# A change to a kernel

A Trainium2 kernel in raw Bass. Each change is traced through the code before it is run; then its result is given, and at the end why.

## The inputs

From the reference program:

~~~python
D_MODEL = 1024
BATCH = 1
SEQ = 1024
DEPTH = 1
DEC_BATCH = 8
DEC_SEQ = 1
PAST_LEN = 2048
PAGE_SIZE = 128
ATT_HEADS = 16
ATT_KV_HEADS = 4
ATT_HEAD_DIM = 64
ATT_GROUP = ATT_HEADS // ATT_KV_HEADS
ATT_WIDTH = ATT_HEADS * ATT_HEAD_DIM
KV_WIDTH = ATT_KV_HEADS * ATT_HEAD_DIM
WINDOW = 128
ATT_BLOCK = WINDOW
N_BUCKETS = 32
MAX_DISTANCE = 128
SSD_HEADS = 16
SSD_HEAD_DIM = 64
SSD_WIDTH = SSD_HEADS * SSD_HEAD_DIM
SSD_GROUPS = 2
SSD_HPG = SSD_HEADS // SSD_GROUPS
D_STATE = 128
CONV_WIDTH = 4
CONV_DIM = SSD_WIDTH + 2 * SSD_GROUPS * D_STATE
SSD_CHUNK = 128
MIX_WIDTH = ATT_WIDTH + SSD_WIDTH
IN_SPLITS = (ATT_WIDTH, KV_WIDTH, KV_WIDTH, SSD_WIDTH, CONV_DIM, SSD_HEADS)
IN_COLS = sum(IN_SPLITS)
N_MEM = 256
MEM_HEADS = 4
MEM_HEAD_DIM = D_MODEL // MEM_HEADS
PEER_HEADS = 8
N_KEYS = 128
N_EXPERTS = N_KEYS * N_KEYS
PEER_TOPK = 16
PEER_QDIM = 256
PEER_HALF = PEER_QDIM // 2
PEER_BLOCK = 128
EPS = 1e-6
kernel_name = 'hymba_swa_ssd_peer_memory_step'
~~~

The reference program's inputs, by name, type and shape:

~~~text
x_prompt: float32 [1, 1024, 1024]
x_sample: float32 [8, 1, 1024]
mem_prompt: float32 [1, 256, 1024]
cache_swa_k: float32 [1, 8, 128, 4, 64]
cache_swa_v: float32 [1, 8, 128, 4, 64]
state_ssm: float32 [1, 8, 16, 64, 128]
state_conv: float32 [1, 8, 3, 1536]
cache_mem_k: float32 [1, 8, 256, 4, 256]
cache_mem_v: float32 [1, 8, 256, 4, 256]
norm_mix_w: float32 [1, 1024]
w_in: float32 [1, 1024, 4112]
attn_sinks: float32 [1, 16]
rel_bias: float32 [32, 16]
attn_norm_w: float32 [1, 1024]
conv_w: float32 [1, 4, 1536]
conv_b: float32 [1, 1536]
dt_bias: float32 [1, 16]
a_log: float32 [1, 16]
d_skip: float32 [1, 16]
ssd_norm_w: float32 [1, 1024]
w_out: float32 [1, 2048, 1024]
norm_mem_w: float32 [1, 1024]
mem_norm_w: float32 [1, 1024]
w_mq: float32 [1, 1024, 1024]
w_mk: float32 [1, 1024, 1024]
w_mv: float32 [1, 1024, 1024]
w_mo: float32 [1, 1024, 1024]
norm_ffn_w: float32 [1, 1024]
peer_wq: float32 [1, 1024, 2048]
peer_keys: float32 [1, 8, 2, 128, 128]
peer_u: float32 [1, 16384, 1024]
peer_v: float32 [1, 16384, 1024]
final_norm_w: float32 [1024]
~~~

## The kernel

This version passes the check below. Parts that the changes do not touch are left out, as marked.

~~~python
from contextlib import ExitStack
import numpy as np
import concourse.bass as bass
from concourse import mybir
F32 = mybir.dt.float32
U32 = mybir.dt.uint32
ALU = mybir.AluOpType
ACT = mybir.ActivationFunctionType
AX = mybir.AxisListType
P = 128
D = 1024
DB = D // P
SEQ = 1024
TILES = SEQ // P
DEC = 8
TOKENS = SEQ + DEC
HEADS, KV, HD = 16, 4, 64
# ... lines 18 to 20 left out
SSD_HEADS, SSD_G, STATE = 16, 2, 128
# ... lines 22 to 34 left out
BANK = 512
class Event:
    def __init__(self, sem, per=1, unit=1):
        self.sem, self.per, self.unit = sem, per, unit
    def last(self, turn):
        return (turn * self.per + 1) * self.unit
    def this(self, turn, k=1):
        return (turn * self.per + 1 + k) * self.unit
# ... lines 43 to 49 left out
        self.full = {b: sem(f"{stage}_bank{b}_full") for b in count}
        self.free = {b: sem(f"{stage}_bank{b}_free") for b in count}
# ... lines 52 to 59 left out
class Stage:
# ... lines 61 to 64 left out
    def buffer(self, name, shape, dt=F32):
        return self.scope.enter_context(self.nc.sbuf_tensor(name, shape, dt))
# ... lines 67 to 69 left out
    def event(self, name, per=1, unit=1):
        return Event(self.semaphore(name), per, unit)
# ... lines 72 to 82 left out
def attention_prompt(nc, io, psum, shared, w_qkv, w_zx):
    ident, bias, sinks, gain = shared["ident"], shared["bias"], shared["sinks"], shared["gain_mix"]
    with Stage(nc) as stage:
        sb, sem, event = stage.buffer, stage.semaphore, stage.event
        x = sb("att_x", [P, D])
        junk = sb("att_junk", [P, D])
        ms = sb("att_ms", [P, 1])
        rstd = sb("att_rstd", [P, 1])
        half = sb("att_half", [P, 1])
        part = sb("att_part", [P, 1])
        hT = sb("att_hT", [P, DB, P])
# ... lines 94 to 97 left out
        turned = sb("att_turned", [P, HEADS, 2 * P])
# ... lines 99 to 125 left out
        x_in = event("att_x_in", 1, 16)
        x_seen = event("att_x_seen", 2)
# ... lines 128 to 133 stand in the diff
        qT_ready = event("att_qT_ready")
        kT_ready, v_ready = event("att_kT_ready"), event("att_v_ready")
        scored = event("att_scored")
        ntop_ready = event("att_ntop_ready", KV)
# ... lines 138 to 141 left out
        o_ready = event("att_o_ready")
        oms_ready = event("att_oms_ready")
        orstd_ready = event("att_orstd_ready")
        out_ready = event("att_out_ready")
        stored = event("att_stored", 1, 16)
# ... lines 147 to 154 left out
        table_loads = [
# ... lines 156 to 158 left out
            (shared["head_mask"][:], io["head_mask"]), (shared["tri"][:], io["tri"]), (shared["far"][:], io["far"]),
# ... lines 160 to 162 left out
        def _(sp):
            def load(t):
                sp.wait_ge(x_seen.sem, x_seen.last(t))
                sp.dma_start(x[:], io["x_prompt"][bass.ds(t * P, P), :]).then_inc(x_in.sem, 16)
# ... lines 167 to 174 stand in the diff
            for dst, src in rows_loads:
                sp.dma_start(dst, src).then_inc(rows_in, 16)
            for dst, src in table_loads:
                sp.dma_start(dst, src).then_inc(tables_in, 16)
# ... lines 179 to 182 left out
            sp.dma_start(io["bias_line"], line).then_inc(line_stored, 16)
# ... lines 184 to 202 stand in the diff
            def begin(name, t):
# ... lines 204 to 206 left out
            def turned(name, t, blocks):
                out, full = begin(name, t)
                for j, block_in in enumerate(blocks):
                    ins = nc.tensor.transpose(out[:, j * P:(j + 1) * P], block_in, ident[:])
                ins.then_inc(full, 1)
            def rows(u):
                pe.wait_ge(x_in.sem, x_in.this(u))
                for h in range(2):
                    turned(f"xT{h}", u, [x[:, (4 * h + j) * P:(4 * h + j + 1) * P] for j in range(4)])
                pe.drain()
                pe.sem_inc(x_seen.sem, 1)
            def project(c, part, u, first_use=False):
                if first_use and part == 0:
                    pe.wait_ge(w_in[c], 16)
                if c == 0 and part == 0:
                    pe.wait_ge(hT_ready.sem, hT_ready.this(u, 2))
# ... lines 223 to 336 left out
        def _(act):
            def squares(u):
                act.wait_ge(x_in.sem, x_in.this(u))
                nc.scalar.activation(junk[:], x[:], ACT.Square, accum_out=ms[:])
                act.drain()
                act.sem_inc(ms_ready.sem, 1)
                act.sem_inc(x_seen.sem, 1)
# ... lines 344 to 386 left out
            def turn(t, u, v, first=False):
# ... lines 388 to 397 left out
                act.wait_ge(o_ready.sem, o_ready.this(t))
# ... lines 399 to 414 left out
        def _(pool):
            def factor(src, dst, ready, done, t):
                pool.wait_ge(ready.sem, ready.this(t))
                nc.gpsimd.tensor_tensor(src[:], src[:], part[:], ALU.mult)
# ... lines 419 to 424 stand in the diff
            nc.gpsimd.memset(half[:], -0.5)
            nc.gpsimd.memset(part[:], 1.0 / D)
            pool.drain()
            pool.sem_inc(rstd_ready.sem, 1)
            pool.sem_inc(orstd_ready.sem, 1)
            factor(ms, rstd, ms_ready, rstd_ready, 0)
            pool.wait_ge(kv_ready.sem, kv_ready.this(0))
            factor(ms, rstd, ms_ready, rstd_ready, 1)
            with pool.Fori(0, TILES - 2) as t:
                pool.wait_ge(kv_ready.sem, kv_ready.this(t + 1))
                factor(ms, rstd, ms_ready, rstd_ready, t + 2)
                factor(oms, orstd, oms_ready, orstd_ready, t)
            for t in range(TILES - 2, TILES):
                factor(oms, orstd, oms_ready, orstd_ready, t)
        @block.vector
        def _(dve):
            def full(name, t):
                f, bank, src = fill(name)
                dve.wait_ge(f.full[bank], f.at(name, t))
# ... lines 444 to 455 stand in the diff
                nc.vector.tensor_scalar(kv[:], src[:], rstd[:], None, ALU.mult).then_inc(free, 1)
                dve.drain()
                dve.sem_inc(kv_ready.sem, 1)
            def next_keys(u, first=False):
                dve.wait_ge(scored.sem, scored.last(u))
# ... lines 461 to 466 left out
                dve.sem_inc(kT_ready.sem, 1)
            def next_values(u, first=False):
                dve.wait_ge(mixed.sem, mixed.last(u))
# ... lines 470 to 474 left out
                dve.sem_inc(v_ready.sem, 1)
# ... lines 476 to 504 left out
            def scaled(t):
# ... lines 506 to 509 left out
                dve.sem_inc(out_ready.sem, 1)
            def turn(t, u, v, first=False):
# ... lines 512 to 525 left out
                if v is not None:
                    rows(v)
                outputs(t, 3)
                dve.drain()
# ... lines 530 to 536 stand in the diff
            dve.wait_ge(rows_turned, 1)
            nc.vector.tensor_copy(shared["gains"][:], psum[7][:, 0:5 * DB].rearrange("p (i b) -> p i b", b=DB))
            nc.vector.tensor_copy(shared["conv"][:], psum[7][:, P:P + (CONV + 1) * CB].rearrange("p (i b) -> p i b", b=CB))
            dve.drain()
            rows(0)
# ... lines 542 to 559 left out
def attention_sample(nc, io, psum, shared, w_qkv):
    ident, sink, gain = shared["ident"], shared["sink_col"], shared["gain_mix"]
    KEYS = WINDOW + 1
    with Stage(nc) as stage:
        sb, sem = stage.buffer, stage.semaphore
        x = sb("sat_x", [DEC, D])
        junk = sb("sat_junk", [DEC, D])
        ms = sb("sat_ms", [DEC, 1])
        rstd = sb("sat_rstd", [DEC, 1])
        half = sb("sat_half", [DEC, 1])
        hT = sb("sat_hT", [P, DB, DEC])
# ... lines 571 to 587 left out
        x_in, cache_in, copied = sem("sat_x_in"), sem("sat_cache_in"), sem("sat_copied")
        x_turned, ms_ready, rstd_ready = sem("sat_x_turned"), sem("sat_ms_ready"), sem("sat_rstd_ready")
        hT_ready, projected, q_ready, kv_ready = sem("sat_hT_ready"), sem("sat_projected"), sem("sat_q_ready"), sem("sat_kv_ready")
        qk_turned, q_heads_ready, k_newT_ready = sem("sat_qk_turned"), sem("sat_q_heads_ready"), sem("sat_k_newT_ready")
        cache_turned, kT_ready, scored = sem("sat_cache_turned"), sem("sat_kT_ready"), sem("sat_scored")
        shifted, esum, p_ready, p_turned = sem("sat_shifted"), sem("sat_esum"), sem("sat_p_ready"), sem("sat_p_turned")
        pT_ready, valued, o_heads_ready, o_in = sem("sat_pT_ready"), sem("sat_valued"), sem("sat_o_heads_ready"), sem("sat_o_in")
        oms_ready, orstd_ready, out_ready = sem("sat_oms_ready"), sem("sat_orstd_ready"), sem("sat_out_ready")
        stored = sem("sat_stored")
# ... lines 597 to 686 left out
        def _(dve):
# ... lines 688 to 744 left out
            nc.vector.tensor_reduce(o_heads[:], wide[:].rearrange("p b g d -> p b d g"), AX.X, ALU.add).then_inc(o_heads_ready, 1)
# ... lines 746 to 758 stand in the diff
        xbc = sb("ssd_xbc", [P, CONV_DIM])
# ... lines 760 to 762 left out
        dt_raw, dt_neg, dt_exp, dt_u, dt_err, dt, decay = (sb("ssd_" + n, [P, NH]) for n in
# ... lines 764 to 782 left out
            return ap.rearrange("p (h d) -> p h d", d=HD)
# ... lines 784 to 790 stand in the diff
            ("yd0", 7), ("G2", 5), ("G3", 6), ("yd1", 4), ("st0", 5), ("st1", 6)])
        def fill(name):
# ... lines 793 to 802 stand in the diff
        taps_done = event("ssd_taps_done", 2)
        cv_ready, cv_used = event("ssd_cv_ready"), event("ssd_cv_used")
        decays_over, xskip_ready = event("ssd_decays_over"), event("ssd_xskip_ready")
        dt_raw_ready, dt_exp_ready, dt_u_ready, dt_log_ready, decay_ready = (
            event("ssd_" + n) for n in ("dt_raw_ready", "dt_exp_ready", "dt_u_ready", "dt_log_ready", "decay_ready"))
        sums_ready, esums_ready = event("ssd_sums_ready"), event("ssd_esums_ready")
        xs_ready, xdt_ready, xend_ready = event("ssd_xs_ready"), event("ssd_xdt_ready"), event("ssd_xend_ready")
        dec_ready, scan_ready, scanned = event("ssd_dec_ready", 4), event("ssd_scan_ready", 4), event("ssd_scanned", 4)
        y_gated, out_ready = event("ssd_y_gated"), event("ssd_out_ready")
        state_ready = event("ssd_state_ready")
        stored = event("ssd_stored", 1, 16)
# ... lines 814 to 816 left out
        def begin_taps(engine, chunk):
            engine.wait_ge(xbcT_ready.sem, xbcT_ready.this(chunk))
            engine.wait_ge(cv_used.sem, cv_used.last(chunk))
# ... lines 820 to 827 left out
        def end_taps(eng, engine, lo, hi):
            n, c, x = hi - lo, cv[:, lo:hi, :], xbcT[:, lo:hi, :]
            eng.tensor_tensor(c, c, conv[:, CONV, lo:hi, None].broadcast_to([P, n, P]), ALU.add)
            eng.tensor_copy(x[:, :, 0:CONV - 1], x[:, :, P:P + CONV - 1])
            engine.drain()
            engine.sem_inc(taps_done.sem, 1)
        block = stage.block()
# ... lines 835 to 856 stand in the diff
            sp.dma_start(io["p_ssm"].rearrange("(j q) n -> q j n", q=P), y[:].rearrange("p (j n) -> p j n", j=DB)).then_inc(tail_out, 16)
# ... lines 858 to 860 left out
        def _(pe):
# ... lines 862 to 865 left out
            def turned(name, t, blocks):
                out, full = begin(name, t)
# ... lines 868 to 879 stand in the diff
                out, full = begin(name, u)
                for b in range(DB):
                    ins = nc.tensor.matmul(out[:, 0:n], hT[:, b, :], w_zx[:, b, col:col + n], start=(b == 0), stop=(b == DB - 1))
                ins.then_inc(full, 1)
            def channels(u):
                pe.wait_ge(xbc_ready.sem, xbc_ready.this(u, 2))
                for n in range(3):
                    turned(f"cT{n}", u, [xbc[:, (4 * n + j) * P:(4 * n + j + 1) * P] for j in range(4)])
            def summed(u):
                pe.wait_ge(decay_ready.sem, decay_ready.this(u))
                out, full = begin("sums", u)
                nc.tensor.matmul(out[:, 0:NH], tri[:], decay[:], start=True, stop=True)
                nc.tensor.matmul(out[:, NH:2 * NH], ones[:], decay[:], start=True, stop=True).then_inc(full, 1)
            def tokens(t):
                pe.wait_ge(cv_ready.sem, cv_ready.this(t))
# ... lines 895 to 908 left out
            def decays(t, n):
                out, full = begin(f"G{n}", t)
                nc.tensor.matmul(out[:].rearrange("p (h l) -> p h l", h=4), ident[:],
                                 far[:, None, :].broadcast_to([P, 4, P]), start=True, stop=False)
                for j in range(4):
                    ins = nc.tensor.matmul(out[:, j * P:(j + 1) * P], decay[:, 4 * n + j:4 * n + j + 1].broadcast_to([P, P]), tri[:],
                                           start=False, stop=(j == 3))
                ins.then_inc(full, 1)
                if n == 3:
                    pe.drain()
                    pe.sem_inc(decays_over.sem, 1)
            def scan(t, n):
                if n == 0:
                    pe.wait_ge(xdt_ready.sem, xdt_ready.this(t))
# ... lines 923 to 931 left out
                pe.sem_inc(scanned.sem, 1)
                if n % 2:
                    pe.sem_inc(f.full[bank], 1)
            def grown(t):
                pe.wait_ge(xend_ready.sem, xend_ready.this(t))
                for g in range(SSD_G):
                    out, full = begin(f"st{g}", t)
# ... lines 939 to 955 stand in the diff
                    decays(t, 1)
                if front:
                    channels(u)
                if back:
                    scan(t, 0)
                    decays(t, 2)
# ... lines 962 to 969 left out
                if front:
                    project("z1", u)
                    pe.drain()
                    pe.sem_inc(projected.sem, 1)
# ... lines 974 to 980 stand in the diff
            with pe.Fori(0, TILES - 1) as t:
# ... lines 982 to 984 left out
            for h in range(2):
                pe.wait_ge(back_fills.free[4 + h], TILES * back_fills.count[4 + h] + 1)
                for j in range(4):
                    ins = nc.tensor.transpose(psum[4 + h][:, j * P:(j + 1) * P], state[:, (4 * h + j) * P:(4 * h + j + 1) * P], ident[:])
                ins.then_inc(state_turned, 1)
        @block.scalar
        def _(act):
            def take(name, t, dst, func=ACT.Copy, **how):
# ... lines 993 to 1004 stand in the diff
                act.drain()
                act.sem_inc(cv_ready.sem, 1)
            def tokens(t):
                for h in range(2):
                    take(f"xs{h}", t, xs[:, h * BANK:(h + 1) * BANK])
# ... lines 1010 to 1016 stand in the diff
            def channels(u):
                act.wait_ge(taps_done.sem, taps_done.last(u))
# ... lines 1019 to 1024 left out
                act.sem_inc(xbcT_ready.sem, 1)
            def softplus_exp(u):
                act.wait_ge(dt_raw_ready.sem, dt_raw_ready.this(u))
                nc.scalar.activation(dt_exp[:], dt_neg[:], ACT.Exp)
                act.drain()
                act.sem_inc(dt_exp_ready.sem, 1)
            def softplus_log(u):
                act.wait_ge(dt_u_ready.sem, dt_u_ready.this(u))
                nc.scalar.activation(dt_neg[:], dt_u[:], ACT.Ln)
                act.drain()
                act.sem_inc(dt_log_ready.sem, 1)
            def decays(t, n):
                act.wait_ge(scanned.sem, scanned.this(t, n - 1) if n >= 2 else scanned.last(t))
                f, bank, src = fill(f"G{n}")
                act.wait_ge(f.full[bank], f.at(f"G{n}", t))
                for j in range(4):
                    nc.scalar.activation(dec[:, n % 2, j, :], src[:, j * P:(j + 1) * P], ACT.Exp,
                                         bias=nsum[:, 4 * n + j:4 * n + j + 1])
                act.drain()
                act.sem_inc(dec_ready.sem, 1)
                act.sem_inc(f.free[bank], 1)
            def gated(t):
# ... lines 1047 to 1049 left out
                act.sem_inc(yms_ready.sem, 1)
            def gates(u):
                act.wait_ge(y_gated.sem, y_gated.last(u))
                for h in range(2):
                    take(f"z{h}", u, zs[:, h * BANK:(h + 1) * BANK], ACT.Silu, scale=rstd[:])
            def summed(u):
                act.wait_ge(sums_ready.sem, sums_ready.this(u))
                nc.scalar.activation(esums[:], sums[:], ACT.Exp)
                nc.scalar.activation(to_end[:], to_end[:], ACT.Exp)
                act.drain()
# ... lines 1060 to 1067 stand in the diff
                    middle(u)
                if back:
                    decays(t, 0)
                if front:
                    softplus_exp(u)
                if back:
                    decays(t, 1)
# ... lines 1075 to 1077 left out
                if back:
                    decays(t, 2)
                    decays(t, 3)
                if front:
                    convolved(u)
                if back:
                    gated(t)
# ... lines 1085 to 1091 stand in the diff
            turn(None, 0)
            with act.Fori(0, TILES - 1) as t:
# ... lines 1094 to 1096 left out
        def _(pool):
            def factor(src, dst, ready, done, t):
                pool.wait_ge(ready.sem, ready.this(t))
                nc.gpsimd.tensor_tensor(src[:], src[:], part[:], ALU.mult)
                pool.drain()
                nc.gpsimd.tensor_scalar(src[:], src[:], EPS, None, ALU.add)
                pool.drain()
                nc.gpsimd.tensor_tensor(dst[:], src[:], half[:], ALU.pow)
# ... lines 1105 to 1112 stand in the diff
                    pool.drain()
                    pool.sem_inc(xskip_ready.sem, 1)
                if u is not None:
# ... lines 1116 to 1119 left out
                if t is not None:
                    factor(yms, yrstd, yms_ready, yrstd_ready, t)
            nc.gpsimd.memset(half[:], -0.5)
# ... lines 1123 to 1129 stand in the diff
            with pool.Fori(0, TILES - 1) as t:
# ... lines 1131 to 1133 left out
        def _(dve):
            def full(name, t):
# ... lines 1136 to 1149 stand in the diff
                dve.drain()
                dve.sem_inc(xdt_ready.sem, 1)
# ... lines 1152 to 1154 left out
                dve.wait_ge(esums_ready.sem, esums_ready.this(t))
                nc.vector.tensor_tensor(by_head(xend[:]), by_head(xdt[:]), per_head(to_end), ALU.mult)
                dve.drain()
                dve.sem_inc(xend_ready.sem, 1)
            def scaled(t):
                dve.wait_ge(stored.sem, stored.last(t))
                dve.wait_ge(yrstd_ready.sem, yrstd_ready.this(t))
                nc.vector.tensor_scalar(out_rows[:], y[:], yrstd[:], None, ALU.mult)
                dve.drain()
                dve.sem_inc(out_ready.sem, 1)
            def begin_y(t):
                for g in range(SSD_G):
                    src, free = full(f"yo{g}", t)
# ... lines 1168 to 1174 stand in the diff
                dve.drain()
                dve.sem_inc(xbc_ready.sem, 1)
                src, free = full("dt", u)
                nc.vector.scalar_tensor_tensor(dt_raw[:], src[:, 0:NH], rstd[:], dt_bias[:], ALU.mult, ALU.add).then_inc(free, 1)
# ... lines 1179 to 1182 left out
                dve.sem_inc(dt_raw_ready.sem, 1)
            def softplus(u):
                dve.wait_ge(dt_exp_ready.sem, dt_exp_ready.this(u))
                nc.vector.tensor_scalar(dt_u[:], dt_exp[:], 1.0, None, ALU.add)
                dve.drain()
                dve.sem_inc(dt_u_ready.sem, 1)
# ... lines 1189 to 1203 left out
            def decays(t, n):
                dve.wait_ge(dec_ready.sem, dec_ready.this(t, n + 1))
                nc.vector.tensor_tensor(dec[:, n % 2], dec[:, n % 2], cb[:, n // 2, None, :].broadcast_to([P, 4, P]), ALU.mult)
                dve.drain()
                dve.sem_inc(scan_ready.sem, 1)
# ... lines 1209 to 1228 left out
            def summed(u):
# ... lines 1230 to 1234 left out
                dve.drain()
# ... lines 1236 to 1243 stand in the diff
                        scaled(t - 1)
# ... lines 1245 to 1247 left out
                if back:
                    decays(t, 0)
                    decays(t, 1)
# ... lines 1251 to 1265 left out
                if back:
# ... lines 1267 to 1270 left out
            dve.wait_ge(rates_ready, 1)
# ... lines 1272 to 1278 stand in the diff
            turn(0, 1, first=True)
            with dve.Fori(1, TILES - 1) as t:
# ... lines 1281 to 1286 left out
def ssd_sample_inputs(nc, io, psum, shared, w_zx):
    ident, gain = shared["ident"], shared["gain_mix"]
    NH = SSD_HEADS
    with Stage(nc) as stage:
        sb, sem = stage.buffer, stage.semaphore
        x, junk, gates = sb("sin_x", [DEC, D]), sb("sin_junk", [DEC, D]), sb("sin_gates", [DEC, D])
        ms, rstd, half = sb("sin_ms", [DEC, 1]), sb("sin_rstd", [DEC, 1]), sb("sin_half", [DEC, 1])
        hT = sb("sin_hT", [P, DB, DEC])
# ... lines 1295 to 1299 left out
        loaded, x_in, x_turned = sem("sin_loaded"), sem("sin_x_in"), sem("sin_x_turned")
        ms_ready, rstd_ready, hT_ready, projected = sem("sin_ms_ready"), sem("sin_rstd_ready"), sem("sin_hT_ready"), sem("sin_projected")
        new_ready, taps_done, cv_ready = sem("sin_new_ready"), sem("sin_taps_done"), sem("sin_cv_ready")
        neg_ready, e_ready, u_ready, log_ready, dt_ready = (sem("sin_" + n) for n in ("neg_ready", "e_ready", "u_ready", "log_ready", "dt_ready"))
        gates_ready, stored = sem("sin_gates_ready"), sem("sin_stored")
# ... lines 1305 to 1399 left out
def memory_kv_and_sample_step(nc, io, psum, shared, mkT, mv, w_out, w_mo, w_out_in):
    ident, gain = shared["ident"], shared["gain_mem"]
    MT = N_MEM // P
    NH = SSD_HEADS
    with Stage(nc) as stage:
        sb, sem = stage.buffer, stage.semaphore
        w_mk, w_mv = w_mo, sb("w_mv", [P, DB, D])
        x, junk = sb("mem_x", [P, MT, D]), sb("mem_junk", [P, D])
        hT = sb("mem_hT", [P, MT, DB, P])
        mk = sb("mem_k", [P, MT, D])
        ms, rstd, half = sb("mem_ms", [P, MT]), sb("mem_rstd", [P, MT]), sb("mem_half", [P, MT])
        x_in, wk_in, wv_in = sem("mem_x_in"), sem("mem_wk_in"), sem("mem_wv_in")
        turned, hT_ready, ms_ready, rstd_ready = sem("mem_turned"), sem("mem_hT_ready"), sem("mem_ms_ready"), sem("mem_rstd_ready")
        projected, k_ready, v_ready, k_turned, stored = (sem("mem_" + n) for n in ("projected", "k_ready", "v_ready", "k_turned", "stored"))
# ... lines 1414 to 1418 left out
        yms, yrstd = sb("step_yms", [DEC, 1]), sb("step_yrstd", [DEC, 1])
        loaded, state_in, rate_ready = sem("step_loaded"), sem("step_state_in"), sem("step_rate_ready")
        drate_ready, dec_ready, state_ready, y_ready = sem("step_drate_ready"), sem("step_dec_ready"), sem("step_state_ready"), sem("step_y_ready")
        state_stored, pairs_stored, y_in, gated, yms_ready, yrstd_ready, out_ready, out_stored = (
            sem("step_" + n) for n in ("state_stored", "pairs_stored", "y_in", "gated", "yms_ready", "yrstd_ready", "out_ready", "out_stored"))
# ... lines 1424 to 1559 left out
    ident = shared["ident"]
    READ = 2
    with Stage(nc) as stage:
        sb, sem, event = stage.buffer, stage.semaphore, stage.event
# ... lines 1564 to 1566 left out
        x1, x2 = sb("read_x1", [P, D]), sb("read_x2", [P, D])
        hT = sb("read_hT", [P, DB, P])
# ... lines 1569 to 1571 left out
        ms, rstd, scale = sb("read_ms", [P, 1]), sb("read_rstd", [P, 1]), sb("read_scale", [P, 1])
# ... lines 1573 to 1575 left out
        xn, gain_ffn = sb("read_xn", [P, D]), sb("read_gain_ffn", [P, D])
# ... lines 1577 to 1586 left out
        mixed_in, x_in = event("read_mixed_in", 1, 16), event("read_x_in", 1, 16)
# ... lines 1588 to 1590 left out
        ms_ready, rstd_ready = event("read_ms_ready"), event("read_rstd_ready")
        hT_ready, qT_ready = event("read_hT_ready"), event("read_qT_ready")
        ntop_ready, p_ready, p_turned, pT_ready, o_ready, oT_ready = (
            event("read_" + n) for n in ("ntop_ready", "p_ready", "p_turned", "pT_ready", "o_ready", "oT_ready"))
        x2_ready, stored = event("read_x2_ready"), event("read_stored", 1, 16)
# ... lines 1596 to 1601 left out
            def rows(t):
                return bass.ds(t * P, P)
# ... lines 1604 to 1608 left out
                sp.dma_start(x[:], io["x_prompt"][rows(t), :]).then_inc(x_in.sem, 16)
            def store_x2(t):
                sp.wait_ge(x2_ready.sem, x2_ready.this(t))
                sp.dma_start(io["x2"][rows(t), :], x2[:]).then_inc(stored.sem, 16)
            def store_xn(t):
                sp.wait_ge(xn_ready.sem, xn_ready.this(t))
                sp.dma_start(io["xn"][rows(t), :], xn[:]).then_inc(xn_stored.sem, 16)
# ... lines 1616 to 1734 left out
            def full(name, t):
                f, bank, src = fill(name)
                act.wait_ge(f.full[bank], f.at(name, t))
                return src, f.free[bank]
# ... lines 1739 to 1789 left out
            def full(name, t):
                f, bank, src = fill(name)
                dve.wait_ge(f.full[bank], f.at(name, t))
                return src, f.free[bank]
# ... lines 1794 to 1860 left out
    ident = shared["ident"]
    ROWS = DEC * MEM_HEADS
    with Stage(nc) as stage:
        sb, sem = stage.buffer, stage.semaphore
        mixed, x, junk, q = sb("rs_mixed", [DEC, 2 * D]), sb("rs_x", [DEC, D]), sb("rs_junk", [DEC, D]), sb("rs_q", [DEC, D])
        mT, hT = sb("rs_mT", [P, 2 * DB, DEC]), sb("rs_hT", [P, DB, DEC])
        ms, rstd, half = sb("rs_ms", [DEC, 1]), sb("rs_rstd", [DEC, 1]), sb("rs_half", [DEC, 1])
# ... lines 1868 to 1874 left out
        xn, gain_ffn = sb("rs_xn", [DEC, D]), sb("rs_gain_ffn", [DEC, D])
# ... lines 1876 to 1881 left out
        loaded, turned, mT_ready, summed, x1_ready = (sem("rs_" + n) for n in ("loaded", "turned", "mT_ready", "summed", "x1_ready"))
        x1_turned, hT_ready, ms_ready, rstd_ready, projected, q_ready = (
            sem("rs_" + n) for n in ("x1_turned", "hT_ready", "ms_ready", "rstd_ready", "projected", "q_ready"))
# ... lines 1885 to 1887 left out
        s_turned, ntop_ready, p_exp, p_ready, p_turned, own_ready = (
            sem("rs_" + n) for n in ("s_turned", "ntop_ready", "p_exp", "p_ready", "p_turned", "own_ready"))
        valued, o_ready, o_turned, oT_ready, read_projected, x2_ready = (
            sem("rs_" + n) for n in ("valued", "o_ready", "o_turned", "oT_ready", "read_projected", "x2_ready"))
        gain_in, blank_ready, ms2_ready, rstd2_ready, xn_ready, stored = (
            sem("rs_" + n) for n in ("gain_in", "blank_ready", "ms2_ready", "rstd2_ready", "xn_ready", "stored"))
# ... lines 1894 to 2060 left out
def expert_mix(nc, io, psum, shared, mkT, mv):
    ident = shared["ident"]
    GT = 2
    N = GT * P
# ... lines 2065 to 2110 left out
        sb, sem = stage.buffer, stage.semaphore
# ... lines 2112 to 2115 left out
        xT = sb("ex_xT", [P, DB, N])
        res, junk = sb("ex_res", [P, D]), sb("ex_junk", [P, BANK])
        gain, gain_ffn = sb("ex_gain", [P, D]), sb("ex_gain_ffn", [P, D])
# ... lines 2119 to 2130 left out
        ms, mean, rstd, minus_half = sb("ex_ms", [P, 2]), sb("ex_mean", [P, 1]), sb("ex_rstd", [P, 1]), sb("ex_minus_half", [P, 2])
# ... lines 2132 to 2136 left out
        hT, rqT = turned_rows[:, 0:DB, :], turned_rows[:, DB:2 * DB, :]
        pT, oT = hT, rqT
        p = sb("pair_p", [P, GT, MEM_HEADS, N_MEM])
        rows = p[:].rearrange("p a h m -> p a (h m)")
        x1 = sb("pair_x1", [P, GT, D])
# ... lines 2142 to 2148 left out
        x_in, res_in = [sem(f"ex_x_in{i}") for i in range(3)], sem("ex_res_in")
        turned, xT_ready = sem("ex_turned"), sem("ex_xT_ready")
# ... lines 2151 to 2157 left out
        summed, ms_ready, mean_ready, rstd_ready, out_ready = (sem("ex_" + n) for n in ("summed", "ms_ready", "mean_ready", "rstd_ready", "out_ready"))
        stored = sem("ex_stored")
# ... lines 2160 to 2165 left out
        x1_ready, x1_turned, hT_ready, rqT_ready = (sem("pair_" + n) for n in ("x1_ready", "x1_turned", "hT_ready", "qT_ready"))
# ... lines 2167 to 2169 left out
        valued, o_ready, o_turned, oT_ready = (sem("pair_" + n) for n in ("valued", "o_ready", "o_turned", "oT_ready"))
# ... lines 2171 to 2202 left out
                sp.dma_start(x_rows[:, tile % 3, :], io["xn"][tile * P:(tile + 1) * P, :]).then_inc(x_in[i], 16)
# ... lines 2204 to 2208 left out
                sp.dma_start(res[:], io["x2"][tile * P:(tile + 1) * P, :]).then_inc(res_in, 16)
# ... lines 2210 to 2228 left out
                    sp.dma_start(x1[:, a, :], io["x_prompt"][tile * P:(tile + 1) * P, :]).then_inc(x1_in, 16)
# ... lines 2230 to 2232 left out
                sp.dma_start(io["x2"][tile * P:(tile + 1) * P, :], x1[:, a, :]).then_inc(x2_stored, 16)
# ... lines 2234 to 2600 left out
            def squares(tile):
                act.wait_ge(summed, tile + 1)
                for c in range(2):
                    nc.scalar.activation(junk[:], res[:, c * BANK:(c + 1) * BANK], ACT.Square, accum_out=ms[:, c:c + 1])
                    act.drain()
                act.sem_inc(ms_ready, 1)
# ... lines 2607 to 2914 left out
def constants():
# ... lines 2916 to 2920 left out
    tri = (s <= l).astype(np.float32)
# ... lines 2922 to 2935 left out
def program(nc, io):
    with ExitStack() as scope:
        def sb(name, shape, dt=F32):
            return scope.enter_context(nc.sbuf_tensor(name, shape, dt))
# ... lines 2940 to 2948 left out
        with ExitStack() as ssd:
            for name in ("tri", "far", "ones"):
                shared[name] = ssd.enter_context(nc.sbuf_tensor(name, [P, P], F32))
            w_zx = ssd.enter_context(nc.sbuf_tensor("w_zx", [P, DB, IN_COLS - 1536], F32))
            with ExitStack() as attention:
                w_qkv = attention.enter_context(nc.sbuf_tensor("w_qkv", [P, DB, 1536], F32))
                with ExitStack() as window:
                    shared["bias"] = window.enter_context(nc.sbuf_tensor("bias", [P, HEADS, 2 * P], F32))
# ... lines 2957 to 2962 left out
        with ExitStack() as memory:
            w_out = memory.enter_context(nc.sbuf_tensor("w_out", [P, 2 * DB, D], F32))
            x1 = memory.enter_context(nc.sbuf_tensor("sample_x1", [DEC, D], F32))
# ... lines 2966 to 2983 left out
_OUTS = {
    "y_prompt": ((SEQ, D), (1, SEQ, D)), "y_sample": ((DEC, D), (DEC, 1, D)),
    "p_swa_k": ((WINDOW, KV * HD), (1, 1, WINDOW, KV, HD)), "p_swa_v": ((WINDOW, KV * HD), (1, 1, WINDOW, KV, HD)),
    "p_ssm": ((SSD_HEADS * HD, STATE), (1, 1, SSD_HEADS, HD, STATE)), "p_conv": ((CONV - 1, CONV_DIM), (1, 1, CONV - 1, CONV_DIM)),
    "p_mem_k": ((N_MEM, D), (1, 1, N_MEM, MEM_HEADS, MEM_HD)), "p_mem_v": ((N_MEM, D), (1, 1, N_MEM, MEM_HEADS, MEM_HD)),
    "s_swa_k": ((DEC, WINDOW, KV * HD), (1, DEC, WINDOW, KV, HD)), "s_swa_v": ((DEC, WINDOW, KV * HD), (1, DEC, WINDOW, KV, HD)),
    "s_ssm": ((DEC * SSD_HEADS, HD, STATE), (1, DEC, SSD_HEADS, HD, STATE)),
    "s_conv": ((DEC, CONV - 1, CONV_DIM), (1, DEC, CONV - 1, CONV_DIM)),
# ... lines 2992 to 2998 stand in the diff
    from concourse.bass_utils import run_bass_kernel_spmd as _run
# ... lines 3000 to 3015 left out
~~~

## The check

Each version is built for the chip and then run in the instruction-level simulator with its race detector on. The run must end, and the outputs must be finite and agree with the reference within bounds. A version can fail by a data race, a semaphore race, a deadlock, NaN or inf, wrong values, a read of memory that it has not written, or a refusal by the build. The simulator fills memory that was never written with NaN and refuses most reads of bytes that still belong to an earlier tile. The race detector takes semaphore waits and drains, with what follows from them, as order. Queue order serves between TensorE's matmuls and transposes, except in the row-tile case below; on another engine it does not order a compute instruction's write after an earlier compute instruction's read, whatever the distance. It also counts as data races, when nothing orders them, two engines on one PSUM bank and 32-partition quadrant, reads included; two matmuls from different row tiles of one tiling mode into one bank and quadrant; and two Pool instructions in which different Q7 cores both read or both write the same 16 partitions, the cores being counted from each operand's start partition. A wait on an engine's compute instruction covers its earlier compute instructions. Most reads of SBUF or PSUM bytes last written under another tensor's name are refused, padding included.

## Change 1, to the kernel above

~~~diff
--- before.py
+++ after.py
@@ -128,6 +128,8 @@
         ms_ready = event("att_ms_ready")
         rstd_ready = event("att_rstd_ready")
         hT_ready = event("att_hT_ready", 2)
+        hT_whole = event("att_hT_whole")
+        hT_stored, rstd_stored = event("att_hT_stored", 1, 16), event("att_rstd_stored", 1, 16)
         projected = event("att_projected")
         q_ready = event("att_q_ready")
         kv_ready = event("att_kv_ready")
@@ -167,8 +169,13 @@
             def store(t):
                 sp.wait_ge(out_ready.sem, out_ready.this(t))
                 sp.dma_start(io["mixed"][bass.ds(t * P, P), 0:D], out_rows[:]).then_inc(stored.sem, 16)
-            sp.sem_inc(x_in.sem, 16)
-            sp.sem_inc(stored.sem, 16)
+            def keep(u):
+                rows = bass.ds(u * P, P)
+                sp.wait_ge(hT_whole.sem, hT_whole.this(u))
+                sp.dma_start(io["hT"][rows, :], hT[:].rearrange("p b t -> p (b t)")).then_inc(hT_stored.sem, 16)
+                sp.dma_start(io["rstd"][rows, :], rstd[:]).then_inc(rstd_stored.sem, 16)
+            for e in (x_in, stored, hT_stored, rstd_stored):
+                sp.sem_inc(e.sem, 16)
             weights = io["w_in"].rearrange("(b p) n -> p b n", p=P)
             sp.dma_start(ident[:], io["ident"]).then_inc(ident_in, 16)
             load(0)
@@ -184,19 +191,24 @@
             sp.wait_ge(line_stored, 16)
             shifted = bass.AP(io["bias_line"].tensor, io["bias_line"].offset, [[1, P], [384, HEADS], [1, 2 * P]])
             sp.dma_start(turned[:], shifted).then_inc(turned_in, 16)
+            keep(0)
             load(1)
+            keep(1)
             load(2)
             sp.dma_start(w_zx[:], weights[:, :, 1536:IN_COLS]).then_inc(zx_in, 16)
+            keep(2)
             with sp.Fori(0, TILES - 3) as t:
                 store(t)
                 load(t + 3)
+                keep(t + 3)
             with sp.Fori(TILES - 3, TILES) as t:
                 store(t)
             sp.wait_ge(kv_ready.sem, kv_ready.this(TILES - 1))
             sp.dma_start(io["p_swa_k"], kv[:, 0:256]).then_inc(tail_out, 16)
             sp.dma_start(io["p_swa_v"], kv[:, 256:512]).then_inc(tail_out, 16)
             sp.wait_ge(tail_out, 32)
-            sp.wait_ge(stored.sem, stored.this(TILES - 1))
+            for e in (stored, hT_stored, rstd_stored):
+                sp.wait_ge(e.sem, e.this(TILES - 1))
             sp.wait_ge(zx_in, 16)
         @block.tensor
         def _(pe):
@@ -419,6 +431,8 @@
                 pool.drain()
                 nc.gpsimd.tensor_scalar(src[:], src[:], EPS, None, ALU.add)
                 pool.drain()
+                if dst is rstd:
+                    pool.wait_ge(rstd_stored.sem, rstd_stored.last(t))
                 nc.gpsimd.tensor_tensor(dst[:], src[:], half[:], ALU.pow)
                 pool.drain()
                 pool.sem_inc(done.sem, 1)
@@ -444,12 +458,14 @@
                 return src, f.free[bank]
             def rows(u):
                 dve.wait_ge(projected.sem, projected.last(u))
+                dve.wait_ge(hT_stored.sem, hT_stored.last(u))
                 for h in range(2):
                     src, free = full(f"xT{h}", u)
                     nc.vector.tensor_tensor(hT[:, 4 * h:4 * h + 4, :], src[:].rearrange("p (b t) -> p b t", b=4),
                                             gain[:, 4 * h:4 * h + 4, None].broadcast_to([P, 4, P]), ALU.mult).then_inc(free, 1)
                     dve.drain()
                     dve.sem_inc(hT_ready.sem, 1)
+                dve.sem_inc(hT_whole.sem, 1)
             def keys_values(u):
                 dve.wait_ge(rstd_ready.sem, rstd_ready.this(u))
                 src, free = full("p2", u)
@@ -530,7 +546,7 @@
                 dve.sem_inc(o_ready.sem, 1)
                 if front:
                     next_values(u)
-            for e in (hT_ready, kv_ready, kT_ready, v_ready, ntop_ready, o_ready, out_ready):
+            for e in (hT_ready, hT_whole, kv_ready, kT_ready, v_ready, ntop_ready, o_ready, out_ready):
                 dve.sem_inc(e.sem, 1)
             nc.vector.memset(out_rows[BUCKETS:BUCKETS + 1, 768:768 + HEADS], FAR).then_inc(far_row, 1)
             nc.vector.memset(shared["ones"][:], 1.0)
@@ -746,13 +762,12 @@
             dve.wait_ge(orstd_ready, 1)
             nc.vector.tensor_scalar(o[:], o[:], rstd[:], None, ALU.mult).then_inc(out_ready, 1)
 def ssd_prompt(nc, io, psum, shared, w_zx):
-    ident, tri, far, ones, gain, conv = (shared[k] for k in ("ident", "tri", "far", "ones", "gain_mix", "conv"))
+    ident, tri, far, ones, conv = (shared[k] for k in ("ident", "tri", "far", "ones", "conv"))
     NH = SSD_HEADS
     with Stage(nc) as stage:
         sb, sem, event = stage.buffer, stage.semaphore, stage.event
-        x = sb("ssd_x", [P, D])
         junk = sb("ssd_junk", [P, D])
-        ms, rstd, yms, yrstd = (sb("ssd_" + n, [P, 1]) for n in ("ms", "rstd", "yms", "yrstd"))
+        rstd, yms, yrstd = (sb("ssd_" + n, [P, 1]) for n in ("rstd", "yms", "yrstd"))
         half, part = sb("ssd_half", [P, 1]), sb("ssd_part", [P, 1])
         hT = sb("ssd_hT", [P, DB, P])
         zs = sb("ssd_zs", [P, D])
@@ -784,7 +799,7 @@
         def per_head(ap, n=NH):
             return ap[:, :, None].broadcast_to([P, n, HD])
         front_fills = Fills(sem, "ssd_front", [
-            ("xT0", 0), ("xT1", 1), ("x0", 2), ("x1", 3), ("x2", 0), ("dt", 1),
+            ("x0", 2), ("x1", 3), ("x2", 0), ("dt", 1),
             ("cT0", 2), ("cT1", 3), ("cT2", 0), ("z0", 1), ("z1", 2), ("sums", 3)])
         back_fills = Fills(sem, "ssd_back", [
             ("xs0", 4), ("xs1", 5), ("bc", 6), ("yo0", 7), ("yo1", 4), ("G0", 5), ("G1", 6),
@@ -793,10 +808,8 @@
             f = front_fills if name in front_fills.place else back_fills
             return f, f.bank(name), psum[f.bank(name)]
         chunks = {"z0": 0, "z1": 512, "x0": 1024, "x1": 1536, "x2": 2048, "dt": 2560}
-        x_in = event("ssd_x_in", 1, 16)
-        x_seen = event("ssd_x_seen", 2)
-        ms_ready, rstd_ready, yms_ready, yrstd_ready = (event("ssd_" + n) for n in ("ms_ready", "rstd_ready", "yms_ready", "yrstd_ready"))
-        hT_ready = event("ssd_hT_ready")
+        hT_in, rstd_in = event("ssd_hT_in", 1, 16), event("ssd_rstd_in", 1, 16)
+        yms_ready, yrstd_ready = event("ssd_yms_ready"), event("ssd_yrstd_ready")
         projected = event("ssd_projected")
         xbc_ready = event("ssd_xbc_ready", 2)
         xbcT_ready = event("ssd_xbcT_ready")
@@ -835,22 +848,24 @@
         @block.sync
         def _(sp):
             def load(t):
-                sp.wait_ge(x_seen.sem, x_seen.last(t))
-                sp.dma_start(x[:], io["x_prompt"][bass.ds(t * P, P), :]).then_inc(x_in.sem, 16)
+                rows = bass.ds(t * P, P)
+                sp.wait_ge(projected.sem, projected.last(t))
+                sp.dma_start(hT[:].rearrange("p b t -> p (b t)"), io["hT"][rows, :]).then_inc(hT_in.sem, 16)
+                sp.dma_start(rstd[:], io["rstd"][rows, :]).then_inc(rstd_in.sem, 16)
             def store(t):
                 sp.wait_ge(out_ready.sem, out_ready.this(t))
                 sp.dma_start(io["mixed"][bass.ds(t * P, P), D:2 * D], out_rows[:]).then_inc(stored.sem, 16)
-            sp.sem_inc(x_in.sem, 16)
-            sp.sem_inc(stored.sem, 16)
+            for e in (hT_in, rstd_in, stored):
+                sp.sem_inc(e.sem, 16)
+            load(0)
             sp.dma_start(rate[:], io["a_log"].broadcast_to([P, NH])).then_inc(loaded, 16)
             sp.dma_start(dt_bias[:], io["dt_bias"].broadcast_to([P, NH])).then_inc(loaded, 16)
             sp.dma_start(skip[:], io["d_skip"].broadcast_to([P, NH])).then_inc(loaded, 16)
-            for t in range(3):
-                load(t)
-            with sp.Fori(0, TILES - 3) as t:
+            load(1)
+            with sp.Fori(0, TILES - 2) as t:
+                load(t + 2)
                 store(t)
-                load(t + 3)
-            with sp.Fori(TILES - 3, TILES) as t:
+            with sp.Fori(TILES - 2, TILES) as t:
                 store(t)
             sp.dma_start(io["p_conv"], xbc[P - CONV + 1:P, :]).then_inc(tail_out, 16)
             sp.wait_ge(state_copied, 2)
@@ -868,12 +883,6 @@
                 for j, block_in in enumerate(blocks):
                     ins = nc.tensor.transpose(out[:, j * P:(j + 1) * P], block_in, ident[:])
                 ins.then_inc(full, 1)
-            def rows(u):
-                pe.wait_ge(x_in.sem, x_in.this(u))
-                for h in range(2):
-                    turned(f"xT{h}", u, [x[:, (4 * h + j) * P:(4 * h + j + 1) * P] for j in range(4)])
-                pe.drain()
-                pe.sem_inc(x_seen.sem, 1)
             def project(name, u):
                 col = chunks[name]
                 n = min(BANK, IN_COLS - 1536 - col)
@@ -939,17 +948,13 @@
                     nc.tensor.matmul(out[:], bm[:, g, :], xend[:, g * BANK:(g + 1) * BANK], start=True, stop=True).then_inc(full, 1)
             def turn(t, u):
                 back, front = t is not None, u is not None
-                if front:
-                    rows(u)
                 if back:
                     tokens(t)
+                    decays(t, 0)
                 if front:
-                    pe.wait_ge(hT_ready.sem, hT_ready.this(u))
+                    pe.wait_ge(hT_in.sem, hT_in.this(u))
                     project("x0", u)
                     project("x1", u)
-                if back:
-                    decays(t, 0)
-                if front:
                     project("x2", u)
                     project("dt", u)
                 if back:
@@ -974,7 +979,7 @@
                     summed(u)
             front_fills.prime(pe)
             back_fills.prime(pe)
-            for e in (x_seen, projected, scanned, cv_used, decays_over):
+            for e in (projected, scanned, cv_used, decays_over):
                 pe.sem_inc(e.sem, 1)
             pe.wait_ge(consts_ready, 1)
             turn(None, 0)
@@ -993,12 +998,6 @@
                 f, bank, src = fill(name)
                 act.wait_ge(f.full[bank], f.at(name, t))
                 nc.scalar.activation(dst, src[:], func, **how).then_inc(f.free[bank], 1)
-            def squares(u):
-                act.wait_ge(x_in.sem, x_in.this(u))
-                nc.scalar.activation(junk[:], x[:], ACT.Square, accum_out=ms[:])
-                act.drain()
-                act.sem_inc(ms_ready.sem, 1)
-                act.sem_inc(x_seen.sem, 1)
             def convolved(u):
                 act.wait_ge(taps_done.sem, taps_done.this(u, 2))
                 nc.scalar.activation(cv[:], cv[:], ACT.Silu)
@@ -1010,7 +1009,7 @@
                 act.drain()
                 act.sem_inc(xs_ready.sem, 1)
             def middle(u):
-                act.wait_ge(rstd_ready.sem, rstd_ready.this(u))
+                act.wait_ge(rstd_in.sem, rstd_in.this(u))
                 take("x1", u, xbc[:, BANK:2 * BANK], scale=rstd[:])
                 act.drain()
                 act.sem_inc(xbc_ready.sem, 1)
@@ -1060,8 +1059,6 @@
                 act.sem_inc(esums_ready.sem, 1)
             def turn(t, u):
                 back, front = t is not None, u is not None
-                if front:
-                    squares(u)
                 if back:
                     tokens(t)
                 if front:
@@ -1085,7 +1082,7 @@
                 if front:
                     gates(u)
                     summed(u)
-            for e in (ms_ready, dt_exp_ready, dt_log_ready, xbcT_ready, esums_ready, cv_ready, xs_ready, dec_ready, yms_ready):
+            for e in (dt_exp_ready, dt_log_ready, xbcT_ready, esums_ready, cv_ready, xs_ready, dec_ready, yms_ready):
                 act.sem_inc(e.sem, 1)
             act.wait_ge(loaded, 48)
             nc.scalar.activation(rate[:], rate[:], ACT.Exp).then_inc(rates_ready, 1)
@@ -1105,8 +1102,6 @@
                 pool.drain()
                 pool.sem_inc(done.sem, 1)
             def turn(t, u):
-                if u is not None:
-                    factor(ms, rstd, ms_ready, rstd_ready, u)
                 if t is not None:
                     pool.wait_ge(xs_ready.sem, xs_ready.this(t))
                     nc.gpsimd.tensor_tensor(by_head(xskip[:]), by_head(xs[:]), per_head(skip), ALU.mult)
@@ -1123,7 +1118,7 @@
             nc.gpsimd.memset(part[:], 1.0 / D)
             nc.gpsimd.memset(xbcT[:, :, 0:CONV - 1], 0.0)
             pool.drain()
-            for e in (rstd_ready, taps_done, xskip_ready, yrstd_ready):
+            for e in (taps_done, xskip_ready, yrstd_ready):
                 pool.sem_inc(e.sem, 1)
             pool.wait_ge(loaded, 48)
             turn(None, 0)
@@ -1136,14 +1131,6 @@
                 f, bank, src = fill(name)
                 dve.wait_ge(f.full[bank], f.at(name, t))
                 return src, f.free[bank]
-            def rows(u):
-                dve.wait_ge(projected.sem, projected.last(u))
-                for h in range(2):
-                    src, free = full(f"xT{h}", u)
-                    nc.vector.tensor_tensor(hT[:, 4 * h:4 * h + 4, :], src[:].rearrange("p (b t) -> p b t", b=4),
-                                            gain[:, 4 * h:4 * h + 4, None].broadcast_to([P, 4, P]), ALU.mult).then_inc(free, 1)
-                dve.drain()
-                dve.sem_inc(hT_ready.sem, 1)
             def tokens(t):
                 dve.wait_ge(xs_ready.sem, xs_ready.this(t))
                 nc.vector.tensor_tensor(by_head(xdt[:]), by_head(xs[:]), per_head(dt), ALU.mult)
@@ -1168,7 +1155,7 @@
                     nc.vector.tensor_tensor(by_head(y[:, g * BANK:(g + 1) * BANK]), by_head(src[:]),
                                             per_head(esums[:, 0, g * SSD_HPG:(g + 1) * SSD_HPG], SSD_HPG), ALU.mult).then_inc(free, 1)
             def middle(u):
-                dve.wait_ge(rstd_ready.sem, rstd_ready.this(u))
+                dve.wait_ge(rstd_in.sem, rstd_in.this(u))
                 for name, at in (("x0", 0), ("x2", 2)):
                     src, free = full(name, u)
                     nc.vector.tensor_scalar(xbc[:, at * BANK:(at + 1) * BANK], src[:], rstd[:], None, ALU.mult).then_inc(free, 1)
@@ -1236,8 +1223,6 @@
                 dve.sem_inc(sums_ready.sem, 1)
             def turn(t, u, first=False):
                 back, front = t is not None, u is not None
-                if front:
-                    rows(u)
                 if back:
                     tokens(t)
                     if not first:
@@ -1272,7 +1257,7 @@
             nc.vector.tensor_scalar(rate[:], rate[:], -1.0, None, ALU.mult)
             dve.drain()
             dve.sem_inc(consts_ready, 1)
-            for e in (hT_ready, xbc_ready, dt_raw_ready, dt_u_ready, decay_ready, sums_ready, xdt_ready, xend_ready,
+            for e in (xbc_ready, dt_raw_ready, dt_u_ready, decay_ready, sums_ready, xdt_ready, xend_ready,
                       scan_ready, y_gated, state_ready, out_ready):
                 dve.sem_inc(e.sem, 1)
             turn(None, 0)
@@ -2992,7 +2977,7 @@
 }
 _SCRATCH = {
     "mixed": (TOKENS, 2 * D), "bias_line": (HEADS, 384), "rows": (DEC, D), "rows2": (DEC, D), "rows3": (DEC, D), "gates": (DEC, D),
-    "dts": (DEC, SSD_HEADS), "bcs": (DEC, 512), "x2": (SEQ + P, D), "xn": (SEQ + P, D),
+    "hT": (SEQ, D), "rstd": (SEQ, 1), "dts": (DEC, SSD_HEADS), "bcs": (DEC, 512), "x2": (SEQ + P, D), "xn": (SEQ + P, D),
 }
 def kernel(**inputs):
     import concourse.bacc as _bacc
~~~

### Trace

1. Inventory, in diff order.
- Attention events: adds `hT_whole` (per 1), `hT_stored` and `rstd_stored` (unit 16).
- Attention SP: adds `keep(u)`, two DMAs from `hT` and `rstd` to DRAM rows `u*128`. It primes four semaphores and places `keep` at 0, 1, 2 and t+3. Final waits cover all three stores.
- Attention Pool: `rstd_stored.last(t)` is awaited before the `pow` into `rstd`.
- Attention DVE: `rows(u)` waits `hT_stored.last(u)` and increments `hT_whole`; priming is extended.
- SSD set-up: `gain`, `x`, `ms` and the x/ms/rstd/hT events go; `hT_in` and `rstd_in` come; `xT0`/`xT1` leave banks 0 and 1.
- SSD SP: `load` waits `projected.last(t)`, then loads `hT` and `rstd`; the loop peels two loads instead of three.
- SSD PE: `rows` removed, `decays(t, 0)` moved ahead of `x0`, wait on `hT_in`.
- SSD ACT, Pool, DVE: `squares`, `factor(ms, ...)` and `rows` removed; `middle` waits `rstd_in`.
- Scratch: `hT` (1024, 1024) and `rstd` (1024, 1).

2. Attention counts. `hT_whole` is primed to 1 by DVE; `this(0)` = 2, met by the increment in `rows(0)`. `hT_stored` is primed to 16; `last(0)` = 16, `last(1)` = 32 after the DMA of `keep(0)`, and `this(7)` = 144 = 16 + 8·16. The `keep` calls are 0, 1, 2 and 3..7 from five trips: eight in all. The counts agree.

3. Is `hT` itself safe around `keep`? `rows(u)` drains after each half, then does `dve.sem_inc(hT_whole.sem, 1)`, so both halves have landed when SP passes `hT_whole.this(u)`. The next overwrite, `rows(u+1)`, waits `hT_stored.last(u+1)` = (u+2)·16, the full count of the DMA of tile u. The Trainium skill's DMA page says that a full increment means all data landed, so the read is over as well. The `hT` half is closed by `dve.wait_ge(hT_stored.sem, hT_stored.last(u))`.

4. Is `rstd` safe in the same `keep`? The only wait in `keep` is `sp.wait_ge(hT_whole.sem, hT_whole.this(u))`. The bytes of `rstd` are written by Pool in `factor(ms, rstd, ms_ready, rstd_ready, u)`, which follows ACT's `squares(u)` and announces itself on `rstd_ready`. So the question is whether DVE has seen `rstd_ready.this(u)` before it raises `hT_whole`.
`rows(u)` waits `projected.last(u)`, `hT_stored.last(u)` and the `xT0`/`xT1` full counts. Those full counts come from PE transposes of `x`, which wait `x_in.this(u)`. None passes through ACT's squares of tile u or Pool's factor of tile u. The DVE wait `rstd_ready.this(u)` stands in `keys_values(u)`, which reads `p2` of tile u. That projection reads the `hT` that `rows(u)` produces, so it comes after `rows(u)`.

5. By hand for u = 1. SP issues `keep(0)`, `load(1)`, then waits `hT_whole` >= 3. Meanwhile Pool runs `factor(..., 1)`: it waits `kv_ready.this(0)`, then `ms_ready.this(1)`, works on `ms`, waits `rstd_stored.last(1)` = 32, and writes `rstd`. DVE's `rows(1)` needs only the transposes, `projected.last(1)` and the first `hT` store. SP's DMA read of `rstd` and Pool's `pow` write for tile 1 are therefore two accesses with no chain between them. The `rstd_stored.last(1)` wait orders Pool only after the read of tile 0, not before or after the read of tile 1. If the DMA comes first, the previous tile's scale is kept.
A middle trip, `keep(5)` at t = 2, comes after `store(2)` and `load(5)`. `load(5)` waits `x_seen.last(5)`, which concerns tile 4; `store(2)` concerns tile 2. Neither covers Pool's write of tile 5. The last one, `keep(7)`, is alike. For u = 0, SP has waited `line_stored` first, whose predecessors at lines 179 to 182 are left out, so tile 0 is not judged. Tile 1 suffices: a data race on `att_rstd`.

6. Could the added waits lock up? At trip t SP does `store(t)`, `load(t+3)`, `keep(t+3)`. `rows(t+3)` needs the projection of tile t+2 and the store of `hT` for tile t+2, the latter launched in an earlier trip. Pool's factor for t+2 waits the `rstd` store of t+1, issued by `keep(t+1)`, earlier as well. In its loop Pool does `factor` of t+2 before that of `oms` for t, while `store(t)` stands behind `keep(t+2)`, which does not need the `oms` of t. No cycle appears in the printed lines.

7. SSD loading counts. `projected` is primed to 1; `load(0)` waits 1, `load(1)` waits 2, `load(7)` waits 8. Loads are 0, 1 and 2..7 from six trips: eight; stores are six plus two. In each trip `load(t+2)` waits `projected` of tile t+1, which belongs to the turn holding the back half of tile t and does not visibly need the store of tile t. `hT` is read only by PE's projections; `pe.drain()` before `pe.sem_inc(projected.sem, 1)` closes its reuse.

8. SSD `rstd` has further readers. `gates(u)` on ACT executes `take(f"z{h}", u, ..., ACT.Silu, scale=rstd[:])` after the full count of `z0` and `z1`. PE signals `projected` straight after `z1`. For tile 0: `projected` becomes 2, SP passes `load(1)` and writes `ssd_rstd`, while ACT only then begins the two `z` reads of `rstd`. Nothing makes SP wait for ACT.
The removed code had that link: Pool's write of `rstd` waited `ms_ready.this(u)`, raised by ACT's `squares(u)`, issued after `gates(u-1)` with `act.drain()` before the increment. That wait left with the block, and `projected.last(t)` says that PE has finished, not that ACT's `gates` has. DVE's readers in `middle` and `dt` are likewise not named by `load`, though `xbc_ready` gives part of that order through PE's `channels`. The ACT read stays open: a second data race, for every tile but the last.

9. Remaining places. Banks: removing `xT0`/`xT1` leaves `x2`, `cT2` on bank 0 and `dt`, `z0` on bank 1, with places computed by `Fills`. The moved `decays(t, 0)` writes bank 5, guarded by `begin`. `ms`, `x` and `gain` have no printed SSD reader left. The DMA shapes match: [128, 1024] against eight blocks of 128, and [128, 1] against [128, 1]. DRAM `hT` and `rstd` are written in attention, and the stage ends on waits for `this(7)`, so the SSD loads read landed data.

10. Weighing. Two unordered pairs on `rstd` exist: the SP read in `keep` against Pool's `pow`, and the SP write in SSD `load` against ACT's gate reads. Both follow from program structure rather than chance timing. The attention one is met first. Wrong scales are a possible consequence, but the race detector should speak earlier. Forecast: a data race on the attention `rstd` buffer.

Verdict before the run: it fails with a data race (chance of passing: 4 in 100).

### Result

The version failed with a data race.

~~~text
RaceCondition: Single-core race (core 0)
READ(att_rstd) without proper synchronization with prior op WRITE(att_rstd) which is Pool instruction #10, but this READ is only synchronized with Pool instructions through #4. The current op is SDMA packets on HWDGE queue of SP (qSPDynamicHW) engines 0,1,2,3,4,5,6,7,8,9,10,11,12,13,14,15 (#22 on engine 0).
Prior Instruction I-1359 :  PL TensorTensor wait:S[att_rstd_stored]>=16 out=[dt.float32@att_rstd_set:[[1, 128], [1, 1]]] in=[dt.float32@att_ms_set:[[1, 128], [1, 1]], dt.float32@att_half_set:[[1, 128], [1, 1]]] op=AluOpType.pow 
Current Instruction I-82 :  SP DMACopy out=[dt.float32@scratch_rstd_set:[[1, 128], [1, 1]]] in=[dt.float32@att_rstd_set:[[1, 128], [1, 1]]] queue=qSPDynamicHW mode=Copy oob_is_err=True cce_op=AluOpType.bypass single_packet=False ant_dge_precooked=True  update:S[att_rstd_stored]+=16
~~~

## Trying a fix

Steps 4 and 5 found it: the DMA read of `att_rstd` has no order after Pool #10. The message's `>=16` is `rstd_stored.last(0)`, so tile 0 already races. `keep` must wait `rstd_ready.this(u)`. Step 8's SSD overwrite is mended too, through `esums_ready.last(t)`.

~~~diff
--- before.py
+++ after.py
@@ -174,4 +174,5 @@
                 sp.wait_ge(hT_whole.sem, hT_whole.this(u))
                 sp.dma_start(io["hT"][rows, :], hT[:].rearrange("p b t -> p (b t)")).then_inc(hT_stored.sem, 16)
+                sp.wait_ge(rstd_ready.sem, rstd_ready.this(u))
                 sp.dma_start(io["rstd"][rows, :], rstd[:]).then_inc(rstd_stored.sem, 16)
             for e in (x_in, stored, hT_stored, rstd_stored):
@@ -852,4 +853,5 @@
                 sp.wait_ge(projected.sem, projected.last(t))
                 sp.dma_start(hT[:].rearrange("p b t -> p (b t)"), io["hT"][rows, :]).then_inc(hT_in.sem, 16)
+                sp.wait_ge(esums_ready.sem, esums_ready.last(t))
                 sp.dma_start(rstd[:], io["rstd"][rows, :]).then_inc(rstd_in.sem, 16)
             def store(t):
~~~

Pool raises `rstd_ready` after the drained `pow`. Pool computes `rstd` of t+3 before `orstd` of t+1, so the wait precedes `store(t + 1)` without needing it. In SSD, ACT's `summed` drains after `gates` and follows DVE's `sums_ready`, which covers the readers of `rstd`; the primed count 1 meets `last(0)`. The remaining risk is a deadlock or an ordering lost with the removed SSD blocks in left-out lines, which seems smaller than the chance of passing. Chance of passing: 82 in 100.

The patched version passed the check.

The run confirms that both waits suffice and cause no deadlock; the patched version was not run on a chip. The patch cures the fault. The SSD wait was never tested alone, so no run shows that it was needed; that rests on step 8's reading of the code. With that wait SP holds the next `rstd` load, and the stores queued behind it, until ACT's `summed` as well as `gates` is over. The printed lines show no further place to mend.

## Why change 1 failed

The rule comes from the Trainium skill's overview page: engines are unsynchronized and meet only through semaphores. Before the change no DMA read the attention `rstd`; Pool's write was ordered with DVE's `keys_values` by `rstd_ready` and `kv_ready`, and SP needed no part in it. The wait added on Pool guards an older store from the next write, the opposite direction. A chip could store a stale or unwritten `rstd` and scale the SSD projections with it.

The trace in hindsight. The forecast was right. Step 4 decided it, and steps 7 and 9 hold as far as the passing run shows. Step 5 argued tile 1 and declined tile 0 because lines behind `line_stored` are left out; the message reports tile 0, so whatever stands there did not order the pair. Step 6 rests partly on left-out lines, and the passing run shows no deadlock with the added waits.

Step 8's second race was not reached by the failing run. The patched version closes it in the same try, so no run reported it.

To carry over. When a change adds a DMA that stores two buffers behind one ready semaphore, trace that semaphore to the writer of each buffer; a wait that guards the next overwrite does not order the store after the write it should read.
